# A change to a kernel

A Trainium2 kernel in raw Bass. Each change is traced through the code before it is run; then its result is given, and at the end why.

## The inputs

From the reference program:

~~~python
D_MODEL = 1024
BATCH = 1
SEQ = 1024
DEPTH = 1
D_MIX = D_MODEL
M_HEADS = 4
M_DH = 96
M_W = M_HEADS * M_DH
M_CHUNK = 64
M_CONV = 4
A_HEADS = 6
A_KV = 2
A_DH = 64
A_W = A_HEADS * A_DH
A_KVW = A_KV * A_DH
WINDOW = 128
S_HEADS = 4
S_DH = 64
S_W = S_HEADS * S_DH
S_BLOCK = 128
EPS = 1e-6
SPLITS = (M_W, M_W, M_HEADS, M_HEADS, M_W,
          A_W, A_KVW, A_KVW, A_W,
          S_W, S_W, S_W, S_W)
N_IN = int(sum(SPLITS))
OFFSETS = tuple(int(o) for o in np.cumsum(SPLITS)[:-1])
DEPTH_2 = 2
N_EVEN = (DEPTH_2 + 1) // 2
N_ODD = DEPTH_2 // 2
NSA_HEADS = 8
HEAD_DIM = 64
KV_GROUPS = 2
HEADS_PER_GROUP = NSA_HEADS // KV_GROUPS
N_BRANCH = 3
CMP_BLOCK = 32
CMP_STRIDE = 16
CMP_HIDDEN = 128
SEL_BLOCK = 64
SEL_TOPK = 8
WINDOW_2 = 512
Q_BLOCK = 128
FORCE_BONUS = 1e4
NEG = -1e30
POOL_WIDTH = D_MODEL // 2
POOL_WINDOWS = (2, 4, 8, 16)
POOL_GROUPS = len(POOL_WINDOWS)
POOL_GROUP_DIM = POOL_WIDTH // POOL_GROUPS
NSA_WIDTH = NSA_HEADS * HEAD_DIM
CONV_WIDTH = 31
def setup_inputs(seed=0):
    out = dict(first_inputs(seed))
    for name, value in second_inputs(seed + 1).items():
        if name != "x":
            out[name + "_2"] = value
    return out
def setup_inputs(seed=0):
    import zlib
    import numpy as np
    out = dict(_drawn_inputs(seed))
    spreads = {}
    factors = {'g_post': 2.948,
     'm_conv_b': 6.396,
     'm_b_i': 64.0,
     'm_norm_g': 4.623,
     'm_skip': 7.615,
     'a_sinks': 43.937,
     'cmp_pos_k_2': 29.645,
     'conv_b_pw1_2': 6.078,
     'conv_b_dw_2': 3.332,
     'conv_ln_b_2': 6.388,
     'conv_b_pw2_2': 3.951,
     'cmp_pos_v_2': 3.131}
    for name, (base, spread) in spreads.items():
        noise = np.random.default_rng([zlib.crc32(name.encode()), seed]).standard_normal(out[name].shape)
        drawn = base * np.exp(spread * noise) if base else spread * noise
        out[name] = __import__('jax').numpy.asarray(drawn.astype(out[name].dtype))
    for name, factor in factors.items():
        out[name] = (out[name] * factor).astype(out[name].dtype)
    return out
~~~

## The kernel

This version passes the check below. Parts that the changes do not touch are left out, as marked.

~~~python
import concourse.bass as bass
from concourse import mybir
from contextlib import ExitStack
F32 = mybir.dt.float32
F32R = mybir.dt.float32r
ALU = mybir.AluOpType
ACT = mybir.ActivationFunctionType
AX = mybir.AxisListType
P = 128
S = 1024
D = 1024
KC = D // P
TB = S // P
EPS = 1e-6
# ... lines 15 to 17 left out
M_H, M_D, M_CONV = 4, 96, 4
# ... lines 19 to 27 left out
VGW = M_W + 2 * M_H
# ... lines 29 to 36 left out
N_EVEN, N_ODD = 16, 15
# ... lines 38 to 43 left out
SLOT = KC * VGW
(V_C, V_BMOD, V_GPRE, V_GPOST, V_MIX, V_FFN, V_BPW1, V_BDW, V_LNG, V_LNB, V_BPW2) = (
    0, 8, 32, 40, 48, 64, 80, 96, 104, 112, 120)
V_WDW, V_FINAL = 128, 376
V_CW, V_CB, V_NG, V_SKIP, V_PS = 384, 400, 404, 408, 412
V_POS = 416
N_COLS = 448
# ... lines 51 to 54 left out
def build(nc, x, c, w_mod, b_mod, g_pre, g_post, w_in, m_conv_w, m_conv_b, m_wq, m_wk, m_b_i, m_b_f,
# ... lines 56 to 60 left out
    with ExitStack() as ctx:
# ... lines 62 to 64 left out
        def place(name, shape, offset, dtype=F32):
            size = 4
            for n in shape[1:]:
                size *= n
            assert offset + size <= ARENA, name
            return nc.alloc_sbuf_tensor_at(name, shape, dtype, offset=base + offset)
        def sem(name):
            return ctx.enter_context(nc.semaphore(name))
        A_RING = 4 * KC * S
        A_SC = A_RING + 4 * 2 * SLOT
        A_SMALL = A_SC + 4 * 4 * S
        A_MAIN = A_SMALL + 4352
        A_BIG = A_MAIN + 4 * KC * S
        A_DISTS = A_BIG + 4 * FC * S
        xt = place("xt", [P, KC, S], 0)
        qt = place("qt", [P, N_H, S], 0, F32R)
        ring = place("ring", [P, 2, SLOT], A_RING)
        ring_parts = place("ring_parts", [P, 2, SLOT], A_RING, F32R)
        sc = place("sc", [P, 4, S], A_SC)
        cols = place("cols", [P, N_COLS], A_SMALL)
        ident = place("ident", [P, P], A_SMALL + 1792)
        ones = place("ones", [P, P], A_SMALL + 2304)
        stat = place("stat", [P, 16, 4], A_SMALL + 2816)
        misc = place("misc", [P, 288], A_SMALL + 3072)
        ht = place("ht", [P, KC, S], A_MAIN)
# ... lines 90 to 107 left out
        PASSES = ((0, 0), (1, 0), (0, 1))
# ... lines 109 to 111 left out
        ps = ctx.enter_context(nc.psum_tensor("ps", [P, 4096], F32))
        def bank(b, n=1):
            return ps[:, 512 * b:512 * (b + n)]
        def part(a, shape=None, parts=P):
            n = 1
            for s_ in shape:
                n *= s_
            v = big[0:parts, a:a + n]
            if len(shape) == 2:
                return v.rearrange("p (a b) -> p a b", a=shape[0])
            if len(shape) == 3:
# ... lines 123 to 131 stand in the diff
        gated_parts = [place("gated_high", [P, 5, S], A_BIG + 4 * 9216, F32R), place("gated_low", [P, 5, S], A_BIG, F32R)]
        mz = part(5120, (M_H, S), M_D)
        mz_packed = part(5120, (3, S))
# ... lines 135 to 148 left out
        xr = place("xr", [P, KC, S], A_BIG + 4 * 14336)
        hin = [h_part[0], place("hin_low", [P, KC, S], A_BIG + 4 * 14336, F32R)]
        mvg_raw = part(0, (KC * VGW,))
        mvg = [place("mvg_high", [P, KC * VGW], A_BIG + 4 * KC * VGW, F32R)[:, :],
               place("mvg_low", [P, KC * VGW], A_BIG, F32R)[:, :]]
        cu = place("cu", [M_D, M_H, S], 0)
        mu = place("mu", [M_D, 2, S + 3], 4 * 4096)
# ... lines 156 to 225 left out
        s.par_in = sem("par_in")
# ... lines 227 to 230 left out
        s.tr_done = sem("tr_done")
        s.cols_ok = sem("cols_ok")
        s.c_act = sem("c_act")
        s.mod_done = sem("mod_done")
        s.x_put = sem("x_put")
        s.par_up = sem("par_up")
        s.mod_used = sem("mod_used")
        s.c_in = sem("c_in")
# ... lines 239 to 244 left out
        s.h_mul = sem("h_mul")
        s.h_hi = sem("h_hi")
        s.h_ok = sem("h_ok")
# ... lines 248 to 268 left out
        s.w_hi = sem("w_hi")
        s.w_split = sem("w_split")
# ... lines 271 to 279 left out
        s.g_out = sem("g_out")
# ... lines 281 to 309 left out
        s.mvg_in = sem("mvg_in")
        s.raw_in = sem("raw_in")
        s.big_hi = sem("big_hi")
        s.big_split = sem("big_split")
        s.d_done = sem("d_done")
        s.conv_done = sem("conv_done")
# ... lines 316 to 332 left out
        s.x_spilled = sem("x_spilled")
# ... lines 334 to 362 left out
        wide_in = [sem("wide_in%d" % i) for i in range(5)]
# ... lines 364 to 369 left out
        T_IN = len(tiles)
        T_MU, T_MZ, T_AZ, T_SZ, T_AQ, T_AK, T_SK, T_SQ = (T_IN + n for n in (0, 4, 8, 11, 13, 16, 17, 19))
# ... lines 372 to 390 left out
        def splits(t):
            return sum(SPLIT[0:t + 1])
        def freed(t):
            if t - 2 in (T_MIX + 6, T_MIX + 7):
                return s.u_split, A_UNITS + 3 * SETS
            if SPLIT[t - 2]:
# ... lines 397 to 403 stand in the diff
            return s.out_odd if t % 2 else s.out_even
        def raw_of(t):
            return ring[:, t % 2, 0:KC * P]
        def parts_of(t):
            return [ring_parts[:, t % 2, KC * P * (1 + p_):KC * P * (2 + p_)] for p_ in range(2)]
        def slot(t, parts=P):
            return ring[0:parts, t % 2, :]
# ... lines 411 to 415 left out
        def stage(eng, name):
            eng.drain().then_inc(s.stage_end, 1)
            eng.wait_ge(s.stage_end, 4 * (STAGES.index(name) + 1))
        J_IN = 0
# ... lines 420 to 515 left out
        N_PAR = 21
# ... lines 517 to 520 left out
        H_OK = {0: 0, 2: 8, 4: 16, 5: 24}
# ... lines 522 to 543 left out
        DOWN_PIECES = [(i, j, min(2, SETS - j)) for i in range(7) for j in range(0, SETS, 2) if i > 1 or j < SETS - 1]
# ... lines 545 to 554 left out
        def stored(l, set_):
            return 32 * ((SETS // 2 + (set_ % 2 == 0)) * l + set_ // 2 + 1)
        def f_slot(q):
# ... lines 558 to 564 stand in the diff
            return ring[:, n, 0:KC * GC] if n < 2 else late[:, n - 2, :]
        def f_split(l, q):
            return UNITS * l + unit_of(q // 2, "3" + "gu"[q % 2]) + 1
        def f_before(q):
            return max(n for n in range(q) if f_slot(n) == f_slot(q))
# ... lines 570 to 620 left out
        x_kept = nc.dram_tensor("x_kept", [P, KC, S], F32)[:, :, :]
        block = ctx.enter_context(nc.Block())
        @block.sync
        def _(sp):
            def load(dst, src, arrived):
                sp.dma_start(dst, src).then_inc(arrived, 16)
            load(misc[:, 8:16], c[0].rearrange("(p k) -> p k", p=P), s.c_in)
            for half in range(2):
# ... lines 629 to 642 stand in the diff
                w, at, pairs = tile_of(t, KC, sum(n for _, n in pieces)), 0, []
                for c0, n in pieces:
# ... lines 645 to 666 stand in the diff
            sp.wait_ge(s.ht_copied, 2 * M_H)
            av_v = av_raw.rearrange("p (k n) -> p k n", k=KC)
            load(av_v[:, :, 0:A_KVW], win_v[:, :, C_AK + A_KVW:C_AK + 2 * A_KVW], s.raw_in)
# ... lines 670 to 682 left out
            for i in range(KC):
                t = T_OUT + i
                tile(t, (tile_of(t, 5, P), w_out[0][M_W:D, P * i:P * i + P].rearrange("(k p) n -> p k n", p=P)))
                if i == 3:
                    sp.wait_ge(s.stage_end, 4 * (STAGES.index("attended") + 1))
# ... lines 688 to 691 left out
            for at, kind in enumerate(NIN_TILES):
# ... lines 693 to 702 left out
                if at == 1:
                    sp.wait_ge(s.g_out, J_OUT + 8)
                    for w1, src in zip(cmp_w1, (cmp_k_w1_2, cmp_v_w1_2)):
                        load(w1, src[0].rearrange("(i q) n -> q i n", q=P), s.raw_in)
                elif at == 2:
                    sp.wait_ge(s.raw_in, 64)
# ... lines 709 to 717 left out
            def ffn_tiles(l):
# ... lines 719 to 728 left out
                def hidden_rows(n):
                    i, j, count = DOWN_PIECES[n]
                    if n >= 2:
                        i_, j_, count_ = DOWN_PIECES[n - 2]
                        sp.wait_ge(s.x_split, B_UNITS * l + SETS * i_ + j_ + count_)
# ... lines 734 to 772 left out
                sp.wait_ge(rows_out[1], stored(l, SETS - 2))
                sp.wait_ge(s.u_split, f_split(l, 2 * SETS - 3))
# ... lines 775 to 795 left out
            for i in range(KC):
                t = T_PW2 + i
                if i < 2:
                    sp.wait_ge((s.gate_out, s.up_out)[i], N_PW + KC)
                tile(t, (tile_of(t, KC, P), p2_v[:, :, P * i:P * i + P]))
            ffn_tiles(1)
            for t in range(TB):
                sp.wait_ge(out_copied(t), t // 2 + 1)
                load(out[0].rearrange("(t p) d -> p t d", p=P)[:, t, :], ht[:, t, :], rows_out[t % 2])
            for j in range(2):
                sp.wait_ge(rows_out[j], stored(1, SETS - 1 - j) + 16 * TB // 2)
        @block.tensor
        def _(pe):
# ... lines 809 to 811 left out
            def group(j):
                if j >= 2:
                    pe.wait_ge(g_free[j % 2], j // 2)
                return bank(2 * (j % 2), 2)
            def feature_chunk(j, w, kk, src, m, norm=None, between=None):
                o = group(j)
                for half in range(2):
                    if half and between is not None:
                        between()
                    for k in range(kk):
                        if norm is not None and half == 0:
                            pe.wait_ge(s.h_ok, H_OK[norm] + k + 1)
                        last = mm(o[0:m, 512 * half:512 * half + 512], w(k), src(k)[:, 512 * half:512 * half + 512],
                                  start=k == 0, stop=k == kk - 1)
                last.then_inc(s.g_out, 1)
            def used():
                pe.drain().then_inc(s.w_used, 1)
            def spread(n):
                pe.wait_ge(s.rs_made, n + 1)
                o = 2048 if n == 2 else 3072
                for t in range(TB):
# ... lines 833 to 857 stand in the diff
                    last = mm(ps[:, 3072 + t:3073 + t], sc[:, 2, P * t:P * t + P], ones[:, 0:1], start=True, stop=True)
                last.then_inc(s.sum_done, 1)
# ... lines 860 to 870 stand in the diff
            hs = lambda k: ht[:, k, :]
            j = [J_IN]
            def wide(t, n, c0, m, count, norm=None):
                w = tile_of(t, KC, n)
                for i in range(count):
                    feature_chunk(j[0], lambda k: w[:, k, c0 + m * i:c0 + m * i + m], KC, hs, m,
                                  norm if i == 0 else None)
                    j[0] += 1
            def tokens(t, n, c0, m, per, stride):
                w = tile_of(t, KC, n)
                for i in range(TB // per):
# ... lines 882 to 886 left out
                    last.then_inc(s.g_out, 1)
                    j[0] += 1
            def gates_turned():
                pe.wait_ge(g_free[1], (J_IN + 5) // 2 + 1)
# ... lines 891 to 895 left out
            def rows_turned():
                pe.wait_ge(s.rows_acted, 2)
                pe.wait_ge(g_free[0], (J_IN + 6) // 2 + 1)
# ... lines 899 to 903 left out
            def split_of(t, width):
                hi, lo = (w[:, 0:KC * width].rearrange("p (k n) -> p k n", k=KC) for w in parts_of(t))
                return lambda p_, k: (hi, lo)[p_][:, k, :]
            def split_chunk(j_, t, m, norm=None, between=None):
                pe.wait_ge(s.w_split, splits(t))
                w, o = split_of(t, m), group(j_)
                order = [(half, k) for half in range(2) for k in range(KC)]
                if norm is not None:
                    order = [(half, k) for k in range(KC) for half in range(2)]
                for half, k in order:
                    if norm is not None and half == 0:
                        pe.wait_ge(s.h_ok, H_OK[norm] + k + 1)
                    if between is not None and half and k == 0:
                        between()
                    for p_, (wp_, rp_) in enumerate(PASSES):
                        last = mm(o[0:m, 512 * half:512 * half + 512], w(wp_, k), hin[rp_][:, k, 512 * half:512 * half + 512],
                                  start=k == 0 and p_ == 0, stop=k == KC - 1 and p_ == 2)
                last.then_inc(s.g_out, 1)
            def split_tokens(j_, pair, n, count, parts):
                pe.wait_ge(s.big_split, count)
                hi, lo = (w.rearrange("p (k n) -> p k n", k=KC) for w in pair)
                for i in range(TB // 2):
# ... lines 926 to 931 left out
                    last.then_inc(s.g_out, 1)
            def filled(n):
                f, k = n // 8, n % 8
                m, o, _ = filling(f)
                t = T_MZ + f // 2
                if k == 0:
                    if f % 2 == 0:
                        pe.wait_ge(s.w_split, splits(t))
# ... lines 940 to 955 left out
            def fill(count):
                for _ in range(count):
                    filled(fills[0])
                    fills[0] += 1
            def queries_keys(t):
# ... lines 961 to 972 left out
                last.then_inc(s.qk_done, 1)
                for h in range(M_H):
# ... lines 975 to 983 stand in the diff
            split_chunk(J_IN + 7, T_MU + 3, M_D)
            fill(16)
            rows_turned()
            fill(2)
# ... lines 988 to 999 left out
            for t in range(TB):
# ... lines 1001 to 1019 left out
                fill(FILLED(t) - fills[0])
                pe.wait_ge(s.ms_weighted, t + 1)
                for h in range(M_H):
# ... lines 1023 to 1029 stand in the diff
                if n >= 2:
                    pe.wait_ge(s.ht_copied, n - 1)
                for b in range(4):
                    last = pe.transpose(ps[0:M_D, 2048 + 512 * (n % 2) + P * b:2048 + 512 * (n % 2) + P * b + P],
                                        mv[:, 4 * half + b, h, 0:M_D], ident[:, :])
                last.then_inc(s.ht_done, 1)
                fill(2)
            fill(8 * FILLS - fills[0])
# ... lines 1038 to 1044 left out
            def first_parts(n):
# ... lines 1046 to 1049 left out
                if k == 0:
                    if f == 0:
                        pe.wait_ge(s.big_split, 5)
                    if f % 4 == 0:
                        pe.wait_ge(s.w_split, splits(t))
# ... lines 1055 to 1232 left out
            def piece_of(un, b):
                p_ = un.piece + b // 4
# ... lines 1235 to 1297 left out
            def split_passes(t, banks, ready=None, count=0, freeing=False):
                pe.wait_ge(s.w_split, splits(t))
                hi, lo = (w.rearrange("p (k n) -> p k n", k=KC) for w in parts_of(t))
# ... lines 1301 to 1456 left out
        def _(a):
            f = a.activation
            chained = [0]
            def chain(ins):
                chained[0] += 1
                ins.then_inc(s.act_chain, 1)
                a.wait_ge(s.act_chain, chained[0])
            def load(dst, src, arrived):
                a.dma_start(dst, src).then_inc(arrived, 16)
# ... lines 1466 to 1470 left out
            a.wait_ge(s.c_in, 16)
            f(misc[:, 8:16], misc[:, 8:16], ACT.Silu).then_inc(s.c_act, 1)
# ... lines 1473 to 1502 left out
            def root(n, eps=EPS):
                if n == 5:
                    a.wait_ge(s.ln_sum, KC // 2)
                else:
                    a.wait_ge(s.sum_done, n - (n > 5))
                f(root_sum, ps[:, 3072:3072 + TB], ACT.Sqrt, bias=eps, scale=1.0 / D).then_inc(s.rs_ready, 1)
            a.wait_ge(s.x_in, 32)
            for t in range(TB):
                last = f(xr[:, t, :] if t < 5 else sc[:, t - 5, :], big[:, D * t:D * t + D], ACT.Square, accum_out=x_square_sums[:, t:t + 1])
            chain(last)
            f(root_sum, x_square_sums, ACT.Sqrt, bias=EPS, scale=1.0 / D).then_inc(s.rs_ready, 1)
            for k in range(KC):
# ... lines 1515 to 1531 stand in the diff
                        a.wait_ge(s.g_rooted, 7 + j - J_NV)
                    else:
                        a.wait_ge(s.g_out, j + 1)
                    src = bank(2 * (j % 2), 2)[0:m, :]
                    for i, (o, func) in enumerate(zip(outs, funcs)):
                        piece = src
                        if per:
                            piece = src[:, 0:per * stride].rearrange("p (b n) -> p b n", b=per)
                            piece = piece[:, :, pieces[i][0]:pieces[i][1]]
                        if len(o.shape) == 4:
                            piece = piece.rearrange("p b (h d) -> p b h d", h=o.shape[2])
                        last = f(o, piece, func, scale=scale)
                    last.then_inc(g_free[j % 2], 1)
                    j += 1
                return j
            w8 = A_D ** -0.5
            cp = lambda o, fn=ACT.Copy, sc_=1.0, m=P: ([o], m, 0, 0, None, [fn], sc_)
            def silu(h):
                a.wait_ge(s.conv_done, h + 1)
                f(cu[:, h, :], cu[:, h, :], ACT.Silu, bias=cols[0:M_D, V_CB + h:V_CB + h + 1]).then_inc(s.cu_ok, 1)
            copied = [0]
            def fill_copies(upto):
                while copied[0] < upto // 8:
# ... lines 1555 to 1557 left out
                    f(z, bank(o)[0:m, :], ACT.Copy).then_inc(s.fill_free, 1)
                    copied[0] += 1
                    if n % 2:
# ... lines 1561 to 1572 stand in the diff
            a.wait_ge(s.rows_made, 1)
            chain(f(hr(2), hr(1), ACT.Abs))
            chain(f(hr(2), hr(2), ACT.Exp, scale=-1.0))
            f(hr(2), hr(2), ACT.Ln, bias=1.0).then_inc(s.rows_acted, 1)
            a.wait_ge(s.conv_done, 1)
            copy_out(J_IN + 6, [cp(mu[:, 0, 3:S + 3], m=M_D)])
            high(T_MZ, KC * M_D)
            a.wait_ge(s.conv_done, 2)
            copy_out(J_IN + 7, [cp(mu[:, 1, 3:S + 3], m=M_D)])
# ... lines 1582 to 1596 left out
            def queries_keys(t):
# ... lines 1598 to 1600 left out
                f(mq[:, t % 2, :], ps[0:M_D, 512:1024], ACT.Copy, scale=M_D ** -0.5).then_inc(s.qk_copied, 1)
# ... lines 1602 to 1622 left out
            f(mst[:, 3], mst[:, 2], ACT.Sqrt, bias=EPS, scale=1.0 / M_D).then_inc(s.ms_root, 1)
# ... lines 1624 to 1630 left out
            f(av_part[0], av_raw, ACT.Copy).then_inc(s.big_hi, 1)
# ... lines 1632 to 1638 left out
            a.wait_ge(s.big_split, 2)
            for k in range(3):
                f(mz_high[k], mz_packed[:, k, :], ACT.Copy).then_inc(s.big_hi, 1)
# ... lines 1642 to 1730 left out
            def hidden_values(kv):
# ... lines 1732 to 1734 left out
                for g in range(2):
                    f(hid[:, g, 0:N_CMP], ps[:, 2048 + N_CMP * g:2048 + N_CMP * g + N_CMP], ACT.Gelu_apprx_tanh,
                      bias=hbias[:, kv:kv + 1]).then_inc(s.cmp_hid, 1)
# ... lines 1738 to 1791 left out
            def n_copies(un):
                for m, (_, blocks) in enumerate(un.pieces):
                    t, p_ = un.turn + m, un.piece + m
# ... lines 1795 to 1821 left out
            for g in range(4):
                a.wait_ge(s.pool_mm, g + 1)
                f(h_part[0][:, 4 + g, :], ps[:, pool_at(g):pool_at(g) + 1024], ACT.Copy,
                  scale=cols[:, V_PS + g:V_PS + g + 1]).then_inc(s.m_hi, 1)
# ... lines 1826 to 1857 left out
            def product_squares(l, n, t0, j0, gain):
# ... lines 1859 to 1863 left out
                for k in range(KC):
# ... lines 1865 to 1873 left out
                    else:
                        f(x_ops[:, 5:7, 0, k - 4, :], xt[:, k, :].rearrange("p (h t) -> p h t", h=2), ACT.Copy,
                          scale=weight(k)).then_inc(s.p_hi, 1)
# ... lines 1877 to 1981 left out
            for c_, n in enumerate(PE_CONV):
# ... lines 1983 to 1989 left out
                for turn, parity in enumerate((1, 0)):
                    a.wait_ge(s.fold_out, 2 * c_ + turn + 1)
                    f(zc[:, n, parity, :], bank(4 * parity), ACT.Identity,
                      bias=cols[:, V_BDW + n:V_BDW + n + 1]).then_inc(s.zc_ok_pe, 1)
# ... lines 1994 to 2002 left out
            for k in range(KC):
                a.wait_ge(s.h_mul, H_MUL[5] + k + 1)
                shift, gain = cols[:, V_LNB + k:V_LNB + k + 1], cols[:, V_LNG + k:V_LNG + k + 1]
                f(planes(h_part[0][:, k, :]), zc[:, k], ACT.Silu, bias=shift, scale=gain)
                if k >= 2:
                    a.wait_ge(s.h_ok, H_OK[5] + k - 1)
                f(planes(sc[:, k % 2, :]), zc[:, k], ACT.Silu, bias=shift, scale=gain).then_inc(s.h_hi, 1)
            product_squares(1, 6, T_PW2, J_PW2, V_FFN + 8)
            a.wait_ge(s.rs_made, 8)
            for t in range(0, TB, 2):
                a.wait_ge(s.ft_done, t + 1)
                f(ht[:, t, :], bank(2 * (t % 3), 2), ACT.Copy, scale=root_col[:, t:t + 1]).then_inc(s.out_even, 1)
        @block.vector
        def _(v):
            tt, ts, stt = v.tensor_tensor, v.tensor_scalar, v.scalar_tensor_tensor
            mul, add, sub, mx = ALU.mult, ALU.add, ALU.subtract, ALU.max
            chained = [0]
            def chain(ins):
                chained[0] += 1
                ins.then_inc(s.dve_chain, 1)
                v.wait_ge(s.dve_chain, chained[0])
# ... lines 2024 to 2043 left out
            def root(n):
                v.wait_ge(s.rs_ready, n + 1)
                v.reciprocal(root_col, root_sum).then_inc(s.rs_made, 1)
                if 0 < n < 7:
                    v.wait_ge(s.rs_wide, n + 1)
            def weighed(k):
                v.wait_ge(*mod_arrived(k))
                if k == 0:
                    v.wait_ge(s.c_act, 1)
                    ts(mod_sum, mod_at[k], misc[:, 8:9], None, mul).then_inc(s.mod_used, 1)
# ... lines 2054 to 2077 stand in the diff
            v.wait_ge(s.mod_done, 2)
            chain(tt(misc[:, 16:32], ps[:, 512:528], cols[:, V_BMOD:V_BMOD + 16], add))
# ... lines 2080 to 2086 stand in the diff
                    if k < KC:
                        if k >= 2:
                            v.wait_ge(s.h_ok, H_OK[norm] + k - 1)
                        stt(sc[:, k % 2, :], xt[:, k, :], cols[:, gain + k:gain + k + 1], bank(6, 2), mul, mul)\
                            .then_inc(s.h_mul, 1)
                    if k >= 1:
                        v.wait_ge(s.h_hi, H_HI[norm] + k)
# ... lines 2094 to 2116 stand in the diff
                    low(T_MZ + lowered[0], KC * (M_D if lowered[0] < M_H else P))
                    lowered[0] += 1
            def convolved(h):
                jm = J_IN + (0, 1, 6, 7)[h]
                v.wait_ge(g_free[jm % 2], jm // 2 + 1)
                w = lambda t: cols[0:M_D, V_CW + 4 * t + h:V_CW + 4 * t + h + 1]
                chain(ts(cu[:, h, :], mu[:, h % 2, 0:S], w(0), None, mul))
                for t in range(1, M_CONV):
                    ins = stt(cu[:, h, :], mu[:, h % 2, t:t + S], w(t), cu[:, h, :], mul, add)
                    if t < M_CONV - 1:
                        chain(ins)
                ins.then_inc(s.conv_done, 1)
# ... lines 2129 to 2141 left out
            ts(hr(1), ps[0:4, 3072:4096], misc[0:4, 1:2], None, add).then_inc(s.rows_made, 1)
# ... lines 2143 to 2179 left out
            for t in range(TB):
# ... lines 2181 to 2187 left out
                for h in range(M_H):
                    stt(ct[:, h, :], ct[:, h, :], car[0:M_D, h, t:t + 1], ps[0:M_D, 3072 + 97 * h:3169 + 97 * h], mul, add)
                v.wait_ge(s.mintra, t + 1)
                for h in range(M_H):
                    last = stt(mv[:, t, h, :], ps[:, 2048 + 97 * h:2145 + 97 * h], rc[:, t, 32 + h:33 + h],
                               intra[:, h, :], mul, add)
                last.then_inc(s.mstate, 1)
            hn = mv.rearrange("p t h d -> p (t h) d")
            m0, m1, m2, m3 = (mst[:, i] for i in range(4))
# ... lines 2197 to 2202 stand in the diff
            chain(tt(hn[:, :, 0:M_D], hn[:, :, 0:M_D], over(f1), mul))
            chain(tt(sqs, hn[:, :, 0:M_D], hn[:, :, 0:M_D], mul))
            v.tensor_reduce(f2, sqs, AX.X, add).then_inc(s.ms_sum, 1)
# ... lines 2206 to 2225 left out
            v.wait_ge(s.big_hi, 2)
            tt(av_part[1], av_raw, av_part[0].bitcast(F32), sub).then_inc(s.big_split, 1)
            for i in range(6):
                low(T_AQ + 2 + i)
                if i == 3:
                    for k in range(3):
                        v.wait_ge(s.big_hi, 3 + k)
                        tt(mz_low[:, k, :], mz_packed[:, k, :], mz_high[k].bitcast(F32), sub).then_inc(s.big_split, 1)
# ... lines 2234 to 2241 left out
            def divided(n):
# ... lines 2243 to 2245 left out
                for m in (n, n + 1):
                    row = weights_row(m)
                    ts(row, row, stat[:, m % 16, 2:3], None, mul).then_inc(s.e_done, 1)
# ... lines 2249 to 2448 left out
            def n_biases(un):
# ... lines 2450 to 2459 left out
                else:
                    if un.row >= 4:
                        before = nsa_soft[un.row - 4]
# ... lines 2463 to 2650 left out
            def add_product(t0, j0, put_one, norm, l, gain):
                weight = lambda k: cols[:, gain + k:gain + k + 1]
                def part_low(op, q, scale=None):
                    raw, hi, lo = x_raw[op][:, q, :], x_ops[:, op, 0, q, :].bitcast(F32), x_ops[:, op, 1, q, :]
# ... lines 2655 to 2879 left out
            pair = cols[:, V_WDW:V_WDW + 16 * N_ODD].rearrange("p (m two n) -> p m two n", two=2, n=KC)
# ... lines 2881 to 2949 left out
            def squares_added(p_):
                v.wait_ge(s.sq_ready, 8 * 4 + 2 * p_ + 2)
                if p_ >= 2:
                    v.wait_ge(s.ln_sum, p_ - 1)
                tt(sc[:, 2 + p_ % 2, :], sc[:, 0, :], sc[:, 1, :], add).then_inc(s.sq_used, 2)
            for k in range(KC):
                stt(zc[:, k], planes(bank(2, 2)), -1.0 / D, zc[:, k], mul, add).then_inc(s.xc_done, 1)
# ... lines 2957 to 2962 left out
            for k in range(KC + 1):
                if k < KC:
                    tt(zc[:, k], zc[:, k], planes(bank(6, 2)), mul).then_inc(s.h_mul, 1)
                if k >= 1:
                    v.wait_ge(s.h_hi, H_HI[5] + k)
                    tt(h_part[1][:, k - 1, :], sc[:, (k - 1) % 2, :], h_part[0][:, k - 1, :].bitcast(F32), sub)\
                        .then_inc(s.h_ok, 1)
# ... lines 2970 to 2976 left out
            for t in range(1, TB, 2):
                v.wait_ge(s.ft_done, t + 1)
                ts(ht[:, t, :], bank(2 * (t % 3), 2), root_col[:, t:t + 1], None, mul).then_inc(s.out_odd, 1)
        @block.gpsimd
        def _(g):
            chained = [0]
            def chain(ins):
                chained[0] += 1
                ins.then_inc(s.pool_chain, 1)
                g.wait_ge(s.pool_chain, chained[0])
# ... lines 2987 to 2992 left out
            select(ident[:, :], [[-1, P]], ALU.not_equal, 1.0, 0, 1).then_inc(s.const_ok, 1)
            dist = ht[:, 0, 0:256]
            chain(g.iota(dist, [[-1, 256]], base=P, channel_multiplier=1, allow_small_or_imprecise_dtypes=True))
            for h in range(A_H):
                o = swa_bias[:, 256 * h:256 * h + 256]
                chain(g.tensor_scalar(o, dist, -a_slope(h), 0.0, ALU.mult, ALU.add))
# ... lines 2999 to 3002 left out
            g.memset(selr, 0.0)
            chain(g.memset(ct, 0.0))
            for h in range(M_H):
# ... lines 3006 to 3011 stand in the diff
                g.wait_ge(s.l_done, n + 1)
                for row, fill in ((keep[:, n % 2, :], 1.0), (weights_row(n), 0.0)):
                    last = select(row[:, un.w - P:un.w], [[-1, P]], ALU.is_gt, fill, 0, 1)
                last.then_inc(s.z_masked, 1)
            stage(g, "attended")
# ... lines 3017 to 3058 left out
            pooled(*U_ORDER[3], flat_ht[:, 0:S + 16], None).then_inc(s.pool_d, 1)
# ... lines 3060 to 3085 left out
~~~

## The check

Each version is built for the chip and then run in the instruction-level simulator with its race detector on. The run must end, and the outputs must be finite and agree with the reference within bounds. A version can fail by a data race, a semaphore race, a deadlock, NaN or inf, wrong values, a read of memory that it has not written, or a refusal by the build. The simulator fills memory that was never written with NaN and refuses most reads of bytes that still belong to an earlier tile. The race detector takes semaphore waits and drains, with what follows from them, as order. Queue order serves between TensorE's matmuls and transposes, except in the row-tile case below; on another engine it does not order a compute instruction's write after an earlier compute instruction's read, whatever the distance. It also counts as data races, when nothing orders them, two engines on one PSUM bank and 32-partition quadrant, reads included; two matmuls from different row tiles of one tiling mode into one bank and quadrant; and two Pool instructions in which different Q7 cores both read or both write the same 16 partitions, the cores being counted from each operand's start partition. A wait on an engine's compute instruction covers its earlier compute instructions. Most reads of SBUF or PSUM bytes last written under another tensor's name are refused, padding included.

## Change 1, to the kernel above

~~~diff
--- before.py
+++ after.py
@@ -123,9 +123,13 @@
                 return v.rearrange("p (a b c) -> p a b c", a=shape[0], b=shape[1])
             return v
         flat_ht = ht[:, :, :].rearrange("p a b -> p (a b)")
-        mod_at = [ring[:, 0, 0:3 * D], ring[:, 1, 0:3 * D], flat_ht[:, 4096:4096 + 3 * D], part(19456, (3 * D,)),
-                  ring[:, 0, 0:3 * D], ring[:, 1, 0:3 * D], flat_ht[:, 4096:4096 + 3 * D], part(3136, (3 * D,))]
-        mod_sum = ht[:, 1:4, :].rearrange("p a b -> p (a b)")
+        flat_ring = ring[:, :, :].rearrange("p a b -> p (a b)")
+        mod_at = [flat_ring[:, 2 * D * i:2 * D * i + 2 * D] for i in range(3)]
+        mod_at += [flat_ht[:, 4 * D:6 * D], flat_ht[:, 6 * D:8 * D], part(19456, (2 * D,)), flat_ht[:, 4 * D:6 * D],
+                   flat_ht[:, 6 * D:8 * D]]
+        mod_sum = flat_ht[:, D:3 * D]
+        gate_raw = place("gate_raw", [P, D], 16384)[:, :]
+        gate_sum = place("gate_sum", [P, D], 16384 + 4 * D)[:, :]
         az = part(0, (3, S))
         sz = part(3072, (2, S))
         gated_raw = part(0, (5, S))
@@ -397,7 +401,9 @@
                 return s.w_split, splits(t - 2)
             return s.w_used, t - 1 - splits(t - 2)
         def mod_arrived(k):
-            return (wide_in[4], 16) if k == 7 else (wide_in[k % 4], 16 * (k // 4 + 1))
+            if k == 5:
+                return s.mvg_in, 16
+            return (wide_in[k], 16) if k < 5 else (wide_in[k - 6], 32)
         def pool_at(g):
             return 1024 * ((J_MIX + 1) % 2) if g == 2 else 2048 + 1024 * (g % 2)
         def out_copied(t):
@@ -558,7 +564,7 @@
             return q % 4
         def f_arrived(l, q):
             every = [f_slot(n) for n in range(2 * SETS)]
-            before = mod_arrived(f_slot(q) + (4 if f_slot(q) < 3 else 0))[1]
+            before = mod_arrived(f_slot(q) + (6 if f_slot(q) < 2 else 0))[1]
             return before + 16 * (l * every.count(f_slot(q)) + every[0:q + 1].count(f_slot(q)))
         def f_raw(q):
             n = f_slot(q)
@@ -629,14 +635,20 @@
                 load(big[:, 4096 * half:4096 * half + 4096].rearrange("p (t d) -> p t d", d=D),
                      x[0].rearrange("(t p) d -> p t d", p=P)[:, 4 * half:4 * half + 4, :], s.x_in)
             def load_mod(k):
-                load(mod_at[k], w_mod[0].rearrange("(p k) n -> p k n", p=P)[:, k, :], mod_arrived(k)[0])
-            for k in range(4):
+                load(mod_at[k], w_mod[0].rearrange("(p k) n -> p k n", p=P)[:, k, 0:2 * D], mod_arrived(k)[0])
+            for k in range(6):
                 load_mod(k)
+            def load_gate(k):
+                if k:
+                    sp.wait_ge(s.mod_used, KC + k)
+                else:
+                    sp.wait_ge(s.conv_done, M_H)
+                load(gate_raw, w_mod[0].rearrange("(p k) n -> p k n", p=P)[:, k, 2 * D:3 * D], s.c_in)
             def tile(t, *pairs):
                 if t >= 2:
                     sp.wait_ge(*freed(t))
                 else:
-                    sp.wait_ge(s.mod_used, 5 + t)
+                    sp.wait_ge(s.mod_used, 3)
                 for dst, src in pairs:
                     load(dst, src, w_ready[t % 2])
             def joined(t, src, pieces):
@@ -645,22 +657,27 @@
                     pairs.append((w[:, :, at:at + n], src[:, :, c0:c0 + n]))
                     at += n
                 tile(t, *pairs)
-            for k in range(4, 7):
-                sp.wait_ge(s.mod_used, k - 3)
+            for k in range(6, KC):
+                sp.wait_ge(s.mod_used, k - 2)
                 load_mod(k)
-            sp.wait_ge(s.tr_done, KC)
-            load_mod(7)
             for h in range(2):
                 joined(T_MU + h, win_v, ((C_MU + M_D * h, M_D),))
+            sp.wait_ge(s.tr_done, KC)
+            sp.wait_ge(s.mod_used, 6)
             load(mvg_raw.rearrange("p (k n) -> p k n", k=KC), win_v[:, :, C_MVG:C_MVG + VGW], s.mvg_in)
             load(qk[:, 0], m_wq[0].rearrange("h d e -> d h e"), s.qk_in)
             load(qk[:, 1], m_wk[0].rearrange("h d e -> d h e"), s.qk_in)
             for h in range(2, M_H):
                 joined(T_MU + h, win_v, ((C_MU + M_D * h, M_D),))
             for h in range(M_H):
+                if h == 3:
+                    load_gate(0)
                 joined(T_MZ + h, win_v, ((C_MZ + M_D * h, M_D),))
             for i in range(3):
+                load_gate(2 * i + 1)
+                load_gate(2 * i + 2)
                 joined(T_AZ + i, win_v, ((C_AZ + P * i, P),))
+            load_gate(7)
             for i in range(2):
                 joined(T_SZ + i, win_v, ((C_SZ + P * i, P),))
             joined(T_AQ, win_v, ((C_AQ, A_D), (C_AQ + 3 * A_D, A_D)))
@@ -833,25 +850,26 @@
                     last = mm(ps[:, o + P * t:o + P * t + P], root_col[:, t:t + 1].to_broadcast([P, P]), ident[:, :],
                               start=True, stop=True)
                 last.then_inc(s.rs_wide, 1)
+            def idle_products(count):
+                for _ in range(count):
+                    mm(ps[:, 2560:2560 + N_COLS], ones[:, :], cols[:, :], start=True, stop=True)
             pe.wait_ge(s.const_ok, 2)
             pe.wait_ge(s.x_in, 32)
             for k in range(KC):
                 b = 2 + 2 * (k % 2)
                 if k >= 2:
                     pe.wait_ge(s.x_put, k - 1)
-                if k == 2:
-                    pe.wait_ge(s.par_in, 16 * N_PAR)
-                    for i, (n, o) in enumerate(((128, 0), (128, 128), (128, 256), (32, V_CW), (32, V_POS))):
-                        last = pe.transpose(ps[:, o:o + n], sc[0:n, 3, P * i:P * i + P], ident[0:n, 0:n])
-                    last.then_inc(s.par_up, 1)
-                    spread(0)
                 for t in range(TB):
                     last = pe.transpose(ps[:, 512 * b + P * t:512 * b + P * t + P],
                                         big[:, D * t + P * k:D * t + P * k + P], ident[:, :])
                 last.then_inc(s.tr_done, 1)
-            def idle_products(count):
-                for _ in range(count):
-                    mm(ps[:, 2560:2560 + N_COLS], ones[:, :], cols[:, :], start=True, stop=True)
+            pe.wait_ge(s.par_in, 16 * N_PAR)
+            for i, (n, o) in enumerate(((128, 0), (128, 128), (128, 256), (32, V_CW), (32, V_POS))):
+                last = pe.transpose(ps[:, o:o + n], sc[0:n, 3, P * i:P * i + P], ident[0:n, 0:n])
+            last.then_inc(s.par_up, 1)
+            spread(0)
+            pe.wait_ge(s.cols_ok, 1)
+            idle_products(5)
             def column_sums(n):
                 pe.wait_ge(s.sq_used, 8 * n if n > 1 else 15)
                 for t in range(TB):
@@ -860,11 +878,9 @@
             def norm_sum(n):
                 column_sums(n)
                 spread(n)
-            pe.wait_ge(s.x_put, KC)
             pe.wait_ge(s.mod_used, KC)
-            for n in range(24):
-                o = 512 + n if n < 16 else 2560 + n
-                last = mm(ps[:, o:o + 1], mod_sum[:, P * n:P * n + P], ones[:, 0:1], start=True, stop=True)
+            for n in range(16):
+                last = mm(ps[:, 512 + n:513 + n], mod_sum[:, P * n:P * n + P], ones[:, 0:1], start=True, stop=True)
                 if n % 8 == 7:
                     last.then_inc(s.mod_done, 1)
             stage(pe, "loaded")
@@ -975,9 +991,27 @@
                     last = mm(ps[:, 1536 + M_D * h:1536 + M_D * h + M_D], cu[:, h, P * t:P * t + P], qk[:, 1, h, :],
                               start=True, stop=True)
                 last.then_inc(s.ktok_done, 1)
+            def first_chunks():
+                pair = [(group(J_IN + i), split_of(T_MU + i, M_D)) for i in range(2)]
+                for k in range(KC):
+                    pe.wait_ge(s.h_ok, H_OK[0] + k + 1)
+                    for i, (o, w) in enumerate(pair):
+                        if k == 0:
+                            pe.wait_ge(s.w_split, splits(T_MU + i))
+                        for half in range(2):
+                            for p_, (wp_, rp_) in enumerate(PASSES):
+                                last = mm(o[0:M_D, 512 * half:512 * half + 512], w(wp_, k),
+                                          hin[rp_][:, k, 512 * half:512 * half + 512],
+                                          start=k == 0 and p_ == 0, stop=k == KC - 1 and p_ == 2)
+                        if k == KC - 1:
+                            last.then_inc(s.g_out, 1)
+            def gate_sums():
+                pe.wait_ge(s.mod_used, 2 * KC)
+                for n in range(KC):
+                    last = mm(ps[:, 1536 + n:1537 + n], gate_sum[:, P * n:P * n + P], ones[:, 0:1], start=True, stop=True)
+                last.then_inc(s.mod_done, 1)
             fills = [0]
-            split_chunk(J_IN, T_MU, M_D, norm=0)
-            split_chunk(J_IN + 1, T_MU + 1, M_D)
+            first_chunks()
             hin_parts = [[h_[:, k, :] for k in range(KC)] for h_ in hin]
             split_tokens(J_IN + 2, mvg, VGW, 1, hin_parts)
             split_chunk(J_IN + 6, T_MU + 2, M_D, between=gates_turned)
@@ -1023,7 +1057,9 @@
                     last = mm(ps[:, 2560 + 97 * h:2560 + 97 * h + 97], weigh[:, t, h, :], mv[:, t, h, :],
                               start=True, stop=True)
                 last.then_inc(s.mo_done, 1)
-            fill(28)
+            fill(4)
+            gate_sums()
+            fill(24)
             pe.wait_ge(s.ht_ready, 1)
             for n in range(2 * M_H):
                 h, half = n // 2, n % 2
@@ -1515,17 +1551,17 @@
                 b = 2 + 2 * (k % 2)
                 a.wait_ge(s.tr_done, k + 1)
                 f(xt[:, k, :], bank(b, 2), ACT.Copy).then_inc(s.x_put, 1)
-            stage(a, "loaded")
-            a.dma_start(x_kept, xt[:, :, :]).then_inc(s.x_spilled, 16)
             def high(t, n=KC * P):
                 a.wait_ge(w_ready[t % 2], arrives[t])
                 f(parts_of(t)[0][:, 0:n], raw_of(t)[:, 0:n], ACT.Copy).then_inc(s.w_hi, 1)
-            high(T_MU, KC * M_D)
+            for i in range(2):
+                high(T_MU + i, KC * M_D)
+            stage(a, "loaded")
+            a.dma_start(x_kept, xt[:, :, :]).then_inc(s.x_spilled, 16)
             for k in range(KC):
                 a.wait_ge(s.h_mul, k + 1)
-                f(hin[0][:, k, :], xr[:, k, :], ACT.Copy).then_inc(s.h_hi, 1)
-                if k == 3:
-                    high(T_MU + 1, KC * M_D)
+                f(hin[0][:, k, :], xr[:, k, :], ACT.Identity, bias=misc[:, 16 + k:17 + k],
+                  scale=misc[:, 40 + k:41 + k] if k < 2 else 1.0).then_inc(s.h_hi, 1)
             def copy_out(j, jobs):
                 for outs, m, per, stride, pieces, funcs, scale in jobs:
                     if j >= J_NV:
@@ -1561,12 +1597,12 @@
                         t = T_MZ + n // 2 + 2
                         high(t, KC * (M_D if t < T_AZ else P))
             hr = lambda i: gate_rows[i]
+            a.wait_ge(s.mvg_in, 32)
+            f(mvg[0], mvg_raw, ACT.Copy).then_inc(s.big_hi, 1)
             a.wait_ge(s.x_spilled, 16)
             copy_out(J_IN, [cp(mu[:, 0, 3:S + 3], m=M_D)])
-            a.wait_ge(s.mvg_in, 16)
-            f(mvg[0], mvg_raw, ACT.Copy).then_inc(s.big_hi, 1)
+            copy_out(J_IN + 1, [cp(mu[:, 1, 3:S + 3], m=M_D)])
             high(T_MU + 2, KC * M_D)
-            copy_out(J_IN + 1, [cp(mu[:, 1, 3:S + 3], m=M_D)])
             high(T_MU + 3, KC * M_D)
             copy_out(J_IN + 2, [([mv[:, 2 * i:2 * i + 2, :, 0:M_D], gi[:, 2 * i:2 * i + 2, :]], P, 2, 512,
                                  [(0, M_W), (M_W, VGW)], [ACT.Copy] * 2, 1.0) for i in range(4)])
@@ -2054,24 +2090,22 @@
                 else:
                     v.wait_ge(s.mod_used, k)
                     stt(mod_sum, mod_at[k], misc[:, 8 + k:9 + k], mod_sum, mul, add).then_inc(s.mod_used, 1)
-            def rooted(k):
-                v.wait_ge(s.x_put, k + 1)
-                tt(xr[:, k, :], xt[:, k, :], bank(6, 2), mul)
-            weighed(0)
-            v.wait_ge(s.par_up, 1)
-            v.tensor_copy(cols[:, :], ps[:, 0:N_COLS]).then_inc(s.cols_ok, 1)
-            weighed(1)
-            root(0)
-            weighed(2)
-            weighed(3)
+            def low(t, n=KC * P):
+                v.wait_ge(s.w_hi, splits(t))
+                hi, lo = parts_of(t)
+                tt(lo[:, 0:n], raw_of(t)[:, 0:n], hi[:, 0:n].bitcast(F32), sub).then_inc(s.w_split, 1)
+            for k in range(KC):
+                weighed(k)
+                if k == 4:
+                    root(0)
+                elif k == 6:
+                    v.wait_ge(s.par_up, 1)
+                    v.tensor_copy(cols[:, :], ps[:, 0:N_COLS]).then_inc(s.cols_ok, 1)
             v.wait_ge(s.rs_wide, 1)
-            rooted(0)
-            for k in range(1, 4):
-                weighed(k + 3)
-                rooted(k)
-            weighed(7)
-            for k in range(4, KC):
-                rooted(k)
+            for k in range(2):
+                tt(xr[:, k, :], xt[:, k, :], bank(6, 2), mul).then_inc(s.h_mul, 1)
+            for i in range(2):
+                low(T_MU + i, KC * M_D)
             v.wait_ge(s.cols_ok, 1)
             v.wait_ge(s.small_in, 96)
             v.tensor_scalar(misc[:, 56:62], misc[:, 2:8], -1.0, None, mul)
@@ -2080,7 +2114,7 @@
             stt(misc[:, 40:48], misc[:, 24:32], 1.0, cols[:, V_GPRE:V_GPRE + 8], add, mul)
             def gate_columns():
                 v.wait_ge(s.mod_done, 3)
-                chain(tt(misc[:, 32:40], ps[:, 2576:2584], cols[:, V_BMOD + 16:V_BMOD + 24], add))
+                chain(tt(misc[:, 32:40], ps[:, 1536:1544], cols[:, V_BMOD + 16:V_BMOD + 24], add))
                 tt(misc[:, 48:56], misc[:, 32:40], cols[:, V_GPOST:V_GPOST + 8], mul)
             def normed(norm, gain, lows):
                 for k in range(KC + 1):
@@ -2094,23 +2128,21 @@
                         tt(lows[k - 1], sc[:, (k - 1) % 2, :], h_part[0][:, k - 1, :].bitcast(F32), sub)\
                             .then_inc(s.h_ok, 1)
             stage(v, "loaded")
-            def low(t, n=KC * P):
-                v.wait_ge(s.w_hi, splits(t))
-                hi, lo = parts_of(t)
-                tt(lo[:, 0:n], raw_of(t)[:, 0:n], hi[:, 0:n].bitcast(F32), sub).then_inc(s.w_split, 1)
-            low(T_MU, KC * M_D)
-            for k in range(KC + 1):
+            for k in range(2):
+                chain(ts(sc[:, k, :], xr[:, k, :], misc[:, 40 + k:41 + k], misc[:, 16 + k:17 + k], mul, add))
+                v.wait_ge(s.h_hi, k + 1)
+                tt(hin[1][:, k, :], sc[:, k, :], hin[0][:, k, :].bitcast(F32), sub).then_inc(s.h_ok, 1)
+            for k in range(2, KC + 1):
                 if k < KC:
-                    ts(xr[:, k, :], xr[:, k, :], misc[:, 40 + k:41 + k], misc[:, 16 + k:17 + k], mul, add).then_inc(s.h_mul, 1)
-                if k >= 1:
+                    stt(xr[:, k, :], xt[:, k, :], misc[:, 40 + k:41 + k], bank(6, 2), mul, mul).then_inc(s.h_mul, 1)
+                if k >= 3:
                     v.wait_ge(s.h_hi, k)
-                    tt(hin[1][:, k - 1, :], xr[:, k - 1, :], hin[0][:, k - 1, :].bitcast(F32), sub).then_inc(s.h_ok, 1)
-            low(T_MU + 1, KC * M_D)
-            gate_columns()
+                    stt(hin[1][:, k - 1, :], xr[:, k - 1, :], misc[:, 15 + k:16 + k], hin[0][:, k - 1, :].bitcast(F32),
+                        add, sub).then_inc(s.h_ok, 1)
+            v.wait_ge(s.big_hi, 1)
+            tt(mvg[1], mvg_raw, mvg[0].bitcast(F32), sub).then_inc(s.big_split, 1)
             v.wait_ge(s.x_spilled, 16)
             chain(v.memset(mu[:, :, 0:3], 0.0))
-            v.wait_ge(s.big_hi, 1)
-            tt(mvg[1], mvg_raw, mvg[0].bitcast(F32), sub).then_inc(s.big_split, 1)
             lowered = [2]
             def fill_lows(upto):
                 while 16 * (lowered[0] - 1) <= upto and lowered[0] < FILLS // 2 + 2:
@@ -2197,6 +2229,7 @@
             f0, f1, f2, f3 = (m.rearrange("p t h -> p (t h)") for m in (m0, m1, m2, m3))
             over = lambda m: m.unsqueeze(2).to_broadcast([P, TB * M_H, M_D])
             v.wait_ge(s.mstate, TB)
+            gate_columns()
             chain(stt(f0, hn[:, :, M_D], -1.0, hn[:, :, M_D], mul, mx))
             chain(tt(m0, m0, rc[:, :, 64:68], mx))
             chain(v.reciprocal(f1, f0))
@@ -3006,6 +3039,14 @@
                 chain(select(selr[:, h, :], [[0, P]], ALU.not_equal, 1.0, -h, 1))
             chain(g.memset(mv[:, :, :, M_D], 1.0))
             stage(g, "loaded")
+            for k in range(KC):
+                g.wait_ge(s.c_in, 16 * (k + 2))
+                if k == 0:
+                    g.tensor_scalar(gate_sum, gate_raw, misc[:, 8:9], 1.0, ALU.mult, ALU.mult).then_inc(s.mod_used, 1)
+                else:
+                    chain(g.tensor_scalar(gate_raw, gate_raw, misc[:, 8 + k:9 + k], 1.0, ALU.mult, ALU.mult))
+                    g.wait_ge(s.mod_used, KC + k)
+                    g.tensor_tensor(gate_sum, gate_sum, gate_raw, ALU.add).then_inc(s.mod_used, 1)
             stage(g, "attention_in")
             for i, un in enumerate(stick_units):
                 n = N_SWA + i
~~~

### Trace

1. Hunks in order.
- `mod_at` becomes 2D wide: three pieces in `ring`, two in `ht`, one in `big`. `mod_sum` is `flat_ht[D:3D]`. `gate_raw` and `gate_sum` are placed at byte 16384 and 20480.
- `mod_arrived` and `f_arrived` are renumbered over `wide_in` and `mvg_in`.
- Sync: six early `load_mod`, `load_gate` on `c_in`, `tile` waits `mod_used` 3, and the mvg load waits `tr_done` and `mod_used` 6.
- PE: parameter transposes and `spread(0)` move after the loop. `idle_products(5)` is added, the wait on `x_put` KC is removed, and 16 mod columns remain.
- PE: `first_chunks` and `gate_sums` (bank 3) are added.
- ACT: `high` for two tiles moves before "loaded", and hin high parts come from Identity with scale and bias.
- DVE: `rooted` is removed, `low` moves up, the normalisation is rewritten, and `gate_columns` moves.
- Pool: a gate accumulation loop is added.

2. Do the `mod_at` pieces fit and recycle? SLOT = 8*392 = 3136, so `ring` holds 6272 floats and three pieces take 6144. Piece 6 reuses piece 3 and waits `mod_used` 4, posted by `weighed(3)`. Piece 7 reuses piece 4 and waits 5. Ring slot 0 (0:3136) covers pieces 0 and 1, slot 1 covers 1 and 2. `tile` waits `mod_used` 3, after all three. `mod_sum` at 1024:3072 misses `dist` at 0:256.

3. Piece 5 is `big` 19456:21504, under `xr` rows 5 and 6 (14336+5120 = 19456). ACT squares write only `xr` rows 0 to 4. DVE writes `xr[:,5]` after `weighed(6)` has waited `mod_used` 6, which covers the read.

4. Arrival counts. Pieces 0 to 4 use `wide_in[k]` at 16, and pieces 6 and 7 use `wide_in[0]`, `wide_in[1]` at 32. Piece 5 takes `mvg_in` 16. The mvg load waits `mod_used` 6, so `weighed(5)` has passed its wait before the count climbs; ACT then waits 32. `f_arrived` starts at 32 for slots 0 and 1, else 16, which matches.

5. Is the mvg destination free? `mvg_raw` is `big` 0:3136, holding x. `tr_done` 8 covers the PE reads. The last transposes followed `x_put` 6, which follows ACT's squares of `big`. Both readers are covered.

6. Follow the PE preamble. Transposes k=0..7 write banks 2,3 for even k and banks 4,5 for odd k. Before k=7, PE waits `x_put` 6. For k=7 they fill ps 2048:3072, and ACT then runs `f(xt[:, 7, :], bank(4, 2), ACT.Copy).then_inc(s.x_put, 1)`, bringing `x_put` to 8.

7. PE continues: wait `par_in`, transposes into bank 0, `par_up`, and `spread(0)`, which waits `rs_made` 1 and writes banks 6,7. It then waits `cols_ok` 1 and runs `idle_products(5)`, each writing `ps[:, 2560:2560 + N_COLS]`, that is 2560:3008 in bank 5. Is ACT's copy of k=7 finished by then?
- `rs_made` comes from DVE after `rs_ready` 1, which ACT posts before its copy loop.
- `cols_ok` comes from DVE after `weighed(0..6)` and `par_up`. `par_up` is PE's own.
- `weighed` waits DMA arrivals, `c_act` (early on ACT) and `mod_used`.
- The DMA issues on sync wait `mod_used` 4 and later 5. None waits `x_put`.
- The old DVE `rooted(k)` waited `x_put` k+1; it is gone. The old `pe.wait_ge(s.x_put, KC)` is gone too.
- `stage(pe, "loaded")` comes after the products.

So PE's strongest knowledge of ACT is `x_put` 6. The write to bank 5, all partitions, is unordered with ACT's read of banks 4,5 for k=7. The same bytes 2560:3008 are involved, so a late copy would also take wrong x values. The Trainium skill's PSUM page says two engines on one bank and quadrant collide and must be semaphore-guarded.

8. Could weight loads delay `cols_ok` enough in practice? Seven mod pieces do arrive first, so the copy probably ends earlier in time. That is timing, not a wait or drain, and does not supply order.

9. Do the 16 mod matmuls collide? They write 512:528, bank 1, which ACT does not read here. The parameter columns in bank 0 are separate. DVE reads 512:528 after `mod_done` 2 and before its "loaded" drain. `first_chunks` uses banks 0 to 3 after that barrier, when ACT has also drained its copies.

10. Normalisation values. For k<2, ACT computes `xr`*gain+shift, and DVE makes the same in `sc`, chained. `hin[1][:,k]` shares `xr`'s bytes; it is written after `h_hi` k+1 and the chained read. For k=2..8, index k-1 takes shift `misc[:,15+k]`, i.e. 16+(k-1). `h_mul` totals 2+6 = 8, `h_ok` 2+6 = 8. Bank 6,7 is last read at k=7, before `h_ok` 8, and the hin-consuming chunks need `h_ok` 8 to finish.

11. `first_chunks`: per k, three passes per half, start at k=0 p_=0, stop at k=7 p_=2; halves 0 and 1 lie in different banks. Two groups use banks 0,1 and 2,3. Accumulation is disjoint per bank.

12. Gates. `gate_raw` and `gate_sum` cover floats 4096:6144, inside `mu` (4096:6150). Load 0 waits `conv_done` 4, after every tap has read `mu`. Loads k wait `mod_used` 8+k, Pool waits `c_in` 16*(k+2) and chains; the final value is 16, as PE awaits. Whether load 7, queued behind `T_AZ+2`, can arrive before PE's `gate_sums` depends on `FILLED` and `fill_lows` calls left out. The last user of bank 3 before `gate_sums` is also left out.

13. Ranking. Step 7 is met in the preamble on every schedule as a missing order. It precedes the unseen gate questions of step 12. The forecast is a data race between PE's idle products in bank 5 and ACT's copy of the eighth transposed block.

Verdict before the run: it fails with a data race (chance of passing: 7 in 100).

### Result

The version failed with a data race.

~~~text
PsumBankConflict: PSUM bank conflict (core 0): PE WRITE(ps) and the earlier Activation READ(ps) both use PSUM bank 5, partitions 0-31, and nothing orders them: the earlier instruction is Activation instruction #45 and engine PE is only synchronized with Activation instructions through #43.
Prior Instruction I-16589 : ACT Activation wait:S[tr_done]>=8 out=[dt.float32@xt_49_set+7168:[[8192, 128], [1, 1024]]] in=[dt.float32@ps_set+2048:[[4096, 128], [1, 1024]], 0, 1, 0] func=ActivationFunctionType.Copy  update:S[x_put]++1
Current Instruction I-972 :  PE Matmult wait:S[cols_ok]>=1 out=[dt.float32@ps_set+2560:[[4096, 128], [1, 448]]] in=[dt.float32@cols_54_set:[[448, 128], [1, 448]], dt.float32@ones_56_set:[[128, 128], [1, 128]]] start_tensor_calc=True stop_tensor_calc=True tile_size=(128, 128) tile_position=(0, 0) 
~~~

## Trying a fix

Step 7 found this fault. The PE Matmult is the first of `idle_products(5)`, writing 2560:3008 in bank 5; Activation instruction #45 is the copy waiting `tr_done` 8. PE is synchronized only through #43, the copy behind `x_put` 6. A wait for `x_put` 8 must precede the products.

~~~diff
--- before.py
+++ after.py
@@ -870,4 +870,5 @@
             spread(0)
             pe.wait_ge(s.cols_ok, 1)
+            pe.wait_ge(s.x_put, KC)
             idle_products(5)
             def column_sums(n):
~~~

`x_put` reaches 8 only when the eighth copy has ended, so every product follows all reads of bank 5. ACT needs only `tr_done` 8 for it, posted earlier, so no cycle of waits arises and no count changes. The risk left is a second fault hidden behind this one: bank 3 around `gate_sums`, or the gate loads against left-out waits and users of the `xt` bytes. Those lines cannot be checked, which keeps the chance moderate. Chance of passing: 66 in 100.

The patched version passed the check.

The run confirms that the wait closes the reported race, with no deadlock and no second fault behind it; the patched version was not run on a chip. The patch cures the fault and keeps the change whole. It rules out any overlap of `idle_products(5)` with the last copies into `xt`. The risks that the forecast placed in left-out lines, around bank 3 and the gate loads, did not show. No other printed place needs the same repair.

## Why change 1 failed

The deciding rule is in the check and in the Trainium skill's PSUM page: accesses of two engines to one bank and quadrant must be ordered by waits or drains, a read against a write included. Before the change, `pe.wait_ge(s.x_put, KC)` stood ahead of the mod sums, whose last eight wrote bank 5 at 2576:2584. The change deleted it and added an earlier write to that bank.

On a chip, overlap would raise `PSUM_COLLISION` and could spoil `xt`. DVE's seven weighings likely outlast the copy, but nothing enforces it (not run).

The trace in hindsight. The forecast was right, and by the real cause. Step 7 decided it, by counting what PE knows of ACT through each semaphore chain. One detail in step 10 is off: the second loop starts at k=2, but `if k >= 3:` lets it form index k-1 only for k=3..8, index 1 being done in the loop before; the totals of 8 stand. Step 12 left open the arrival of gate load 7 and the earlier user of bank 3, both resting on left-out lines. The patched version differs from the failing one only by the one added wait and passed, so the check found no deadlock or race there; that settles nothing about the chip.

To carry over. When a change removes a wait, or adds or moves a matmul into a PSUM bank, check that some chain of waits or drains orders the matmul after the last access of another engine to that bank and quadrant. Count the semaphore value actually waited for, not elapsed time.
